# A change to a kernel

A Trainium2 kernel in raw Bass. Each change is traced through the code before it is run; then its result is given, and at the end why.

## The inputs

From the reference program:

~~~python
D_MODEL = 1024
BATCH = 1
SEQ = 256
DEPTH = 2
GRID_W = 64
CTX_LEN = 256
N_MIXERS = 4
N_MOD = 9
BLOCK_Q = 128
ROPE_BASE = 10000.0
EPS = 1e-6
NEG_INF = -1e30
D_FF = 2816
GQA_HEADS = 16
GQA_KV_HEADS = 4
GQA_HEAD_DIM = 64
GQA_WINDOW = 128
DIFF_HEADS = 8
DIFF_HEAD_DIM = 64
HGRN_HEADS = 8
HGRN_KEY_DIM = 128
HGRN_VAL_DIM = D_MODEL // HGRN_HEADS
HGRN_CHUNK = 64
MLA_HEADS = 16
MLA_Q_LORA = 256
MLA_KV_LORA = 256
MLA_NOPE = 64
MLA_ROPE = 32
MLA_V_DIM = 64
RET_HEADS = 4
RET_DK = 128
RET_DV = 128
RET_CHUNK = 128
RET_THETA = 10000.0
DIL_HEADS = 8
DIL_DH = 64
DIL_PATTERNS = ((128, 1), (512, 4), (2048, 16))
DIL_BLOCK = 128
ROPE_THETA = 500000.0
ROT_DIM = DIL_DH // 4
GLA_HEADS = 4
GLA_DK = (D_MODEL // 2) // GLA_HEADS
GLA_DV = D_MODEL // GLA_HEADS
GLA_LOWRANK = 16
GLA_TAU = 16.0
GLA_CHUNK = 64
FFN_HIDDEN = 2816
EVEN_IN = sum(EVEN_SIZES)
EVEN_MIX = RET_HEADS * RET_DV + DIL_HEADS * DIL_DH
GLA_IN = sum(GLA_SIZES)
GLA_MIX = GLA_HEADS * GLA_DV
def setup_inputs(seed=0):
    out = dict(first_inputs(seed))
    for name, value in second_inputs(seed + 1).items():
        if name != "x":
            out[name + "_2"] = value
    return out
def setup_inputs(seed=0):
    import zlib
    import numpy as np
    out = dict(_drawn_inputs(seed))
    spreads = {}
    factors = {'gqa_sinks': 8.0, 'diff_subln_w': 2.794, 'gla_b_a_2': 2.782}
    for name, (base, spread) in spreads.items():
        noise = np.random.default_rng([zlib.crc32(name.encode()), seed]).standard_normal(out[name].shape)
        drawn = base * np.exp(spread * noise) if base else spread * noise
        out[name] = jnp.asarray(drawn.astype(out[name].dtype))
    for name, factor in factors.items():
        out[name] = (out[name] * factor).astype(out[name].dtype)
    return out
~~~

## The kernel

This version passes the check below. Parts that the changes do not touch are left out, as marked.

~~~python
import math
from contextlib import ExitStack
import numpy as np
import concourse.bass as bass
from concourse import mybir
F32 = mybir.dt.float32
F32R = mybir.dt.float32r
U32 = mybir.dt.uint32
ACTF = mybir.ActivationFunctionType
ALU = mybir.AluOpType
AX = mybir.AxisListType
P = 128
S = 256
D = 1024
DT = D // P
FF = 2816
FT = FF // P
KH = FT // 2
NMOD = 9
EPS = 1e-6
NEG = -1e30
H_GQA, KV_GQA, HD = 16, 4, 64
H_DIFF = 8
# ... lines 24 to 31 stand in the diff
    for base in range(0, P, period):
        for block in range(0, dim, 2 * half):
            for j in range(half):
# ... lines 35 to 38 left out
def rope_angles(kind):
    pos = np.arange(S, dtype=np.float32)
    if kind == "axial":
        inv = (10000.0 ** (-np.arange(0, 32, 2, dtype=np.float32) / 32)).astype(np.float32)
        row, col = np.floor(pos / 64), pos % 64
        ang = np.concatenate([row[:, None] * inv, row[:, None] * inv, col[:, None] * inv, col[:, None] * inv], -1)
        return np.tile(ang, (1, 2)).T
    if kind == "ret":
# ... lines 47 to 56 left out
    for kind in ("axial", "ret", "dil"):
# ... lines 58 to 85 left out
    return {k: np.ascontiguousarray(v.astype(v.dtype if v.dtype == np.uint32 else np.float32)) for k, v in c.items()}
COLS = {"norm_w": 48, "final_norm_w": 8, "ada_b": 144, "pre2": 16, "mix2": 16, "post2": 16, "final2": 8,
        "subln": 1, "sinks": 16}
# ... lines 89 to 97 stand in the diff
    with ctx:
        def sem(name):
            return ctx.enter_context(nc.semaphore(name))
        def sb(name, shape, dt=F32, stack=ctx):
            return stack.enter_context(nc.sbuf_tensor(name, shape, dt))
        xT = sb("xT", [P, DT, 2 * S])
        XH = sb("XH", [P, DT, 2 * S], F32R)
        XL = sb("XL", [P, DT, 2 * S], F32R)
        raw = sb("raw", [P, 4, KH, P])
        WH = sb("WH", [P, 4, KH, P], F32R)
        WL = sb("WL", [P, 4, KH, P], F32R)
        mods = sb("mods", [P, 2 * ADA_TILES, 2])
        scaleA = sb("scaleA", [P, 2, 3, DT, 2])
        gates = sb("gates", [P, 2, 3, DT, 2])
        halves = sb("halves", [P, 2, DT])
        cols = sb("cols", [P, N_COLS])
        csil = sb("csil", [P, DT, 2])
        ones_d = sb("ones_d", [P, P])
        ones_e = sb("ones_e", [P, P])
        ones_1 = sb("ones_1", [P, P])
        ident = sb("ident", [P, P])
        sq = sb("sq", [P, 2, 2 * S])
# ... lines 120 to 124 left out
        token = sb("token", [P, 16])
        def arena(*specs):
            stack = ExitStack()
# ... lines 128 to 134 stand in the diff
        rope_t = lambda n: [(f"{n}_cos", [P, S], F32), (f"{n}_sin", [P, S], F32), (f"{n}_rot", [P, P], F32)]
        (g_proj, g_ks, g_vn, g_o, g_mask, g_swap, g_rt, g_nsink, g_cos, g_sin, g_rot, *g_att) = arena(
            ("g_proj", [P, 12, 2 * S], F32), ("g_ks", [P, 2, 2 * S], F32), ("g_vn", [P, 4, 256], F32),
            ("g_o", [P, 4, 1024], F32), ("g_mask", [P, 2, 512], F32), ("g_swap", [P, P], F32), ("g_rt", [P, 2, S], F32),
            ("g_nsink", [P, 16], F32), *rope_t("g"), *att_tiles("g"))
        (d_q, d_kv, d_vn, d_o, d_ss, d_rt, d_lam, d_lw, d_zero, d_cos, d_sin, d_rot, *d_att) = arena(
# ... lines 141 to 143 left out
        (r_proj, r_vn, r_o, l_o, r_rt, r_mask, r_dmask, r_sm, r_cos, r_sin, r_rot, l_cos, l_sin, l_rot, *l_att) = arena(
# ... lines 145 to 147 left out
        (a_proj, a_vn, a_kn, a_o, a_la, a_zm, a_b, a_el, a_st, a_sm, a_sum, a_mask, a_low, a_w2, a_ba,
         a_wr, a_wh, a_wl) = arena(
# ... lines 150 to 154 left out
            ("a_wr", [P, DT, P], F32), ("a_wh", [P, DT, P], F32R), ("a_wl", [P, DT, P], F32R))
        a_eb = a_zm[:, :, :].rearrange("p a (h n) -> p (a h) n", h=2)
        a_en = a_b
# ... lines 158 to 168 stand in the diff
        piece_done = sem("piece_done")
        act_bank = sem("act_bank")
        dve_bank = sem("dve_bank")
# ... lines 172 to 174 left out
        sq_ready = sem("sq_ready")
        sq_sum = sem("sq_sum")
# ... lines 177 to 179 left out
        n_low = sem("n_low")
# ... lines 181 to 185 left out
        def rows(w):
            return w.rearrange("(k p) n -> p k n", p=P)
        gemms = []
        state = {"p0": 0, "e0": 0, "r0": 0, "norms": 0, "hid": 0, "split": 0}
        steps = []
        def add(g):
# ... lines 192 to 195 left out
            else:
                state["e0"] += g.iters
            gemms.append(g)
            steps.append(("gemm", g))
            return g
        def x_in(k, t):
# ... lines 202 to 204 left out
        def norm(t, weight, shift=None, mode="split"):
            n = dict(i=state["norms"], t=t, weight=weight, shift=shift, mode=mode, h0=state["split"],
                     last=gemms[-1] if gemms and steps[-1][0] != "norm" else None)
            state["norms"] += 1
            state["split"] += DT if mode == "split" else 0
            steps.append(("norm", n))
            return n
        def ada_norm(l, n, t):
            return norm(t, lambda k, half: scaleA[:, l, n, k, half:half + 1],
                        lambda k, half: mods[:, l * ADA_TILES + 3 * n * DT + k, half:half + 1])
# ... lines 215 to 224 stand in the diff
            steps.append(("ffn_end", None))
        def proj(n, w, iters, t, dst, col0=0):
            w = rows(w)
            return add(Gemm("proj", iters, DT, t, lambda i, b: w[:, :, bass.ds(i * 512 + (col0 + P * b), P)],
                            x_in, lambda k: (n_low, n["h0"] + k + 1), dst=dst))
        def out_proj(w, t, ready, gate):
            w = rows(w)
            return add(Gemm("res", 2, DT, t, lambda i, b: w[:, :, bass.ds(i * 512 + P * b, P)],
                            x_in, ready, gate=gate))
        gate1 = lambda l, n: (lambda d, half: gates[:, l, n, bass.ds(d, 1), half:half + 1].rearrange("p o h -> p (o h)"))
        gate2 = lambda n: (lambda d, half: halves[:, n, bass.ds(d, 1)])
        mix_out = [sem(f"mix_out{m}") for m in range(4)]
        dil_out = sem("dil_out")
# ... lines 238 to 256 stand in the diff
            ffn(n, S, gate2(0), A["ffn_pre_w_gate_2"][l], A["ffn_pre_w_up_2"][l], A["ffn_pre_w_down_2"][l])
            n = plain_norm("mix2", l)
            if l == 0:
                mixer(2, n, [(A["ab_w_in_2"][0], 7, S, r_proj, 0)], A["ab_w_out_2"][0], S, gate2(1))
            else:
                mixer(3, n, [(A["gla_w_in_2"][0], 6, S, a_proj, 0)], A["gla_w_out_2"][0], S, gate2(1))
            n = plain_norm("post2", l)
            ffn(n, S, gate2(0), A["ffn_post_w_gate_2"][l], A["ffn_post_w_up_2"][l], A["ffn_post_w_down_2"][l])
        plain_norm("final2", 0, "out")
        following = {id(g): nxt for g, nxt in zip(gemms, gemms[1:] + [None])}
        def res_tile(g, i, b):
            return i * 2 + b // 2 if g.k == KH else i * 4 + b
# ... lines 269 to 304 left out
        class Att:
            def __init__(self, name, jobs, tiles, cols_o, onat, sink=False, x0=0, out=None, squares=None):
                self.jobs, (self.s, self.p, self.pt, self.small) = jobs, tiles
                self.cols, self.sink, self.onat, self.x0, self.squares = cols_o, sink, onat, x0, squares
                self.scores = sem(f"{name}_scores")
                self.max = sem(f"{name}_max")
                self.exp = sem(f"{name}_exp")
                self.norm = sem(f"{name}_norm")
                self.turned = sem(f"{name}_turned")
                self.pt_ready = sem(f"{name}_pt_ready")
                self.o_done = sem(f"{name}_o_done")
                self.o_read = sem(f"{name}_o_read")
                self.o_turned = sem(f"{name}_o_turned")
                self.o_high = sem(f"{name}_o_high")
                self.o_free = out
                self.squared = sem(f"{name}_squared")
# ... lines 321 to 363 left out
        class HeadNorm:
            def __init__(self, name, data, chunks, joined, centre, gate, x0, out, scale=None):
                self.data, self.chunks, self.joined, self.centre = data, chunks, joined, centre
                self.gate, self.x0, self.out, self.scale = gate, x0, out, scale
                self.mean = sem(f"{name}_mean")
                self.centred = sem(f"{name}_centred")
                self.squared = sem(f"{name}_squared")
                self.var = sem(f"{name}_var")
                self.root = sem(f"{name}_root")
                self.gated = sem(f"{name}_gated")
                self.high = sem(f"{name}_high")
                self.sig = sem(f"{name}_sig")
# ... lines 376 to 384 left out
        for kind, what in steps:
            if kind == "gemm":
                seen = what
            if kind == "mix":
                last_proj[what] = seen
# ... lines 390 to 397 left out
            total += 16 * len(consts[m])
            tables_at[m] = total
        turn_before_mix = {0: 2, 1: 5, 2: 8, 3: 11}
# ... lines 401 to 416 stand in the diff
                    for b in range(4):
                        if g.p0 > 0 or not isinstance(i, int):
                            sp.wait_ge(split_done, 4 * it + (b - 3))
                        sp.dma_start(raw[:, b, 0:g.k, :], g.src(i, b)).then_inc(raw_ready[b], 16)
                load(0)
                with sp.Fori(1, g.iters) as i:
                    load(i)
        @block.gpsimd
        def _(pool):
            pool.dma_start(cols[:, :], A["cols"]).then_inc(in_loaded, 16)
# ... lines 427 to 433 stand in the diff
                        pool.wait_ge(gs["zero"], 1)
                        pool.dma_start(a_wr[:, :, 0:GLA_R], rows(A["gla_w_in_2"][0])[:, :, 3072:3072 + GLA_R]).then_inc(tables, 16)
                    else:
# ... lines 437 to 461 stand in the diff
                down = g.k == KH
                if g.kind == "res":
                    out = bank[4 + (b // 2 if down else b % 2)]
                    if not down or a == 0:
                        r = g.r0 + (2 * i + b // 2 if down else 4 * i + b)
                        pe.wait_ge(res_done, r + 1)
                else:
                    out = bank[b]
                    pe.wait_ge(dve_bank if a else act_bank, 2 * (g.e0 + i) + (1 + b // 2))
                for k in range(g.k):
                    kk = k + (KH * a if down else 0)
                    if first and (b < 2 if down else b == 0):
                        pe.wait_ge(*g.ready(kk))
                    high, low = g.rhs(kk, g.t)
                    start = k == 0 and (a == 0 or not down)
                    stop = k == g.k - 1 and (a == 1 or not down)
                    o = out[:, 0:g.t]
                    nc.tensor.matmul(o, WH[:, b, k, :], high, start=start, stop=False)
                    nc.tensor.matmul(o, WH[:, b, k, :], low, start=False, stop=False)
                    last = nc.tensor.matmul(o, WL[:, b, k, :], high, start=False, stop=stop)
                last.then_inc(piece_done, 1)
# ... lines 483 to 489 stand in the diff
                for k in range(DT):
                    pe.wait_ge(sq_ready, DT * n["i"] + k + 1)
                    nc.tensor.matmul(bank[6][:, 0:n["t"]], ones_d[:, :], sq[:, k % 2, 0:n["t"]], start=(k == 0),
                                     stop=(k == DT - 1)).then_inc(sq_sum, 1)
            def banks_free(g):
                pe.wait_ge(act_bank, 2 * (g.e0 + g.iters) + 2)
                pe.wait_ge(dve_bank, 2 * (g.e0 + g.iters) + 2)
                pe.wait_ge(res_done, g.r0 + 2)
            def rotate(m):
                for n, (src, tile, rot, _, _) in enumerate(ropes[m]):
                    if n >= 4:
                        pe.wait_ge(rot_read[m], n - 3)
                    nc.tensor.matmul(bank[n % 4][:, 0:S], rot[:, :], src[:, tile, 0:S], start=True,
# ... lines 503 to 582 left out
            def mix1():
# ... lines 584 to 593 left out
                for h in range(H_DIFF):
                    pe.wait_ge(dif_scaled, 1 + h // 4)
                    for t in range(2):
                        c0 = (h % 2) * S + t * P
# ... lines 598 to 624 left out
            def mix3():
# ... lines 626 to 639 left out
                for h in range(H_GLA):
                    for t in range(2):
                        c0 = (h % 2) * S + t * P
# ... lines 643 to 652 left out
                for h in range(H_GLA):
# ... lines 654 to 673 left out
                    for e in range(2):
# ... lines 675 to 678 left out
                        for n in range(1, 4):
                            c0 = e * 256 + n * 64
                            last = nc.tensor.matmul(o[:, c0:c0 + 64], a_st[:, h % 2, n - 1, e * P:(e + 1) * P],
# ... lines 682 to 686 left out
            for kind, what in steps:
                if kind == "gemm":
                    gemm(what)
                elif kind == "norm":
                    norm_sums(what)
                elif kind == "mix":
                    mixes[what]()
        @block.scalar
        def _(act):
            count = [0]
            def link(ins):
                count[0] += 1
# ... lines 699 to 704 stand in the diff
                act.wait_ge(raw_ready[b], (g.p0 // 4 + i) * 16 + 16)
                if g.p0 > 0 or not isinstance(i, int):
                    act.wait_ge(piece_done, q - 3)
# ... lines 708 to 710 left out
            def body(g, i, ahead):
                q = g.p0 + 4 * i
                t = g.t
                for b in range(4):
                    if g.kind == "up" and b % 2 == 0:
                        act.wait_ge(piece_done, q + (b + 1))
                        nc.scalar.activation(sg[:, b // 2, 0:t], bank[b][:, 0:t], ACTF.Silu).then_inc(act_bank, 1)
                    if g.kind == "proj" and b % 2 == 0:
                        act.wait_ge(piece_done, q + (b + 1))
                        nc.scalar.activation(g.dst[:, bass.ds(i * 4 + b, 1), 0:t], bank[b][:, 0:t].rearrange("p (o n) -> p o n", o=1),
                                             ACTF.Copy).then_inc(act_bank, 1)
                    if g.kind == "up" and b == 2:
                        hidden(g, i, 0)
                    if ahead:
                        high(*ahead, b)
                    if g.kind == "up" and b == 3:
                        hidden(g, i, 1)
            def hidden(g, i, half):
                f = 2 * i + half
                act.wait_ge(dve_bank, 2 * (g.e0 + i) + (3 + half))
                nc.scalar.activation(HH[:, bass.ds(f, 1), 0:g.t], hf[:, half:half + 1, 0:g.t], ACTF.Copy).then_inc(hid_high, 1)
            def gemm(g):
# ... lines 733 to 738 left out
                nxt = following[id(g)]
                body(g, g.iters - 1, (nxt, 0) if nxt else None)
            def norm_act(n):
                t = n["t"]
                for k in range(DT):
                    if n["last"]:
                        act.wait_ge(res_done, x_ready(n, k))
                    if k == 0 and not n["last"] and n["i"] > 0:
                        act.wait_ge(n_mul, DT * n["i"])
                    if k >= 2 or n["i"] > 0:
                        act.wait_ge(sq_sum, DT * n["i"] + k - 1)
                    nc.scalar.activation(sq[:, k % 2, 0:t], xT[:, k, 0:t], ACTF.Square).then_inc(sq_ready, 1)
                act.wait_ge(sq_sum, DT * n["i"] + DT)
                nc.scalar.activation(rstd[:, 0:t], bank[6][:, 0:t], ACTF.Sqrt, bias=eps[:, 0:1]).then_inc(n_root, 1)
                if n["mode"] != "split":
                    return
                for k in range(DT):
                    act.wait_ge(n_mul, DT * n["i"] + k + 1)
# ... lines 757 to 763 left out
            def store_v(m):
                for n, (_, dst) in enumerate(v_groups(m)):
                    act.wait_ge(v_turned[m], n + 1)
                    nc.scalar.activation(dst, bank[6 + n % 2][:, :].rearrange("p (g n) -> p g n", g=4), ACTF.Copy).then_inc(v_stored[m], 1)
            def attention(a):
                jobs, n = a.jobs, len(a.jobs)
                for s in range(n + 6):
# ... lines 771 to 792 left out
                    if a.squares is None and s >= 6 and jobs[s - 6]["last"]:
                        o = jobs[s - 6]["o"]
                        act.wait_ge(a.o_turned, o + 1)
                        nc.scalar.activation(XH[:, a.x0 + o, 0:a.cols], bank[1 + 2 * (o % 2)][:, 0:a.cols], ACTF.Copy).then_inc(a.o_high, 1)
            def head_norm(h):
                for c in range(h.chunks):
                    d = h.data[:, 2 * c:2 * c + 2, :]
                    dst = sq[:, c % 2, :].rearrange("p (e n) -> p e n", e=2)
# ... lines 801 to 804 left out
                    nc.scalar.activation(dst, d, ACTF.Square).then_inc(h.squared, 1)
                    if h.gate:
                        src, t0 = h.gate
                        if c >= 2:
                            act.wait_ge(h.gated, c - 1)
                        nc.scalar.activation(sg[:, c % 2, :].rearrange("p (e n) -> p e n", e=2),
                                             src[:, t0 + 2 * c:t0 + 2 * c + 2, :], ACTF.Silu).then_inc(h.sig, 1)
                    act.wait_ge(h.var, c + 1)
                    nc.scalar.activation(tn[:, c % 2, :].rearrange("p (e n) -> p e n", e=2), stat_of(h, 2 + c % 2), ACTF.Sqrt,
                                         bias=eps[:, 0:1]).then_inc(h.root, 1)
# ... lines 815 to 817 left out
            def mix0():
                act.wait_ge(act_bank, 2 * (last_proj[0].e0 + last_proj[0].iters) + 2)
# ... lines 820 to 824 left out
            def mix1():
# ... lines 826 to 830 left out
                nc.scalar.activation(d_ss[:, :], d_ss[:, :], ACTF.Sqrt, scale=1.0 / P, bias=eps[:, 0:1]).then_inc(dif_root, 1)
# ... lines 832 to 842 left out
            def mix3():
# ... lines 844 to 848 left out
                nc.scalar.activation(a_la[:, :, :], a_la[:, :, :], ACTF.Ln, bias=ones_1[:, 0:1]).then_inc(gs["ln"], 1)
# ... lines 850 to 865 left out
            for kind, what in steps:
                if kind == "gemm":
                    gemm(what)
                elif kind == "norm":
                    norm_act(what)
# ... lines 871 to 877 stand in the diff
            act.wait_ge(out_done, 16)
        @block.vector
        def _(dve):
            count = [0]
            def link(ins):
                count[0] += 1
                ins.then_inc(dve_self, 1)
                dve.wait_ge(dve_self, count[0])
            turns = [0]
            def release():
                turns[0] += 1
                nc.vector.memset(token[:, turns[0]:turns[0] + 1], 0.0).then_inc(arena_free, 1)
# ... lines 890 to 896 stand in the diff
            def low(g, i, b):
# ... lines 898 to 923 stand in the diff
            def body(g, i, ahead):
                q, t = g.p0 + 4 * i, g.t
                down = g.k == KH
                for b in range(4):
                    if g.kind == "up":
                        half = b // 2
                        if b % 2:
                            dve.wait_ge(piece_done, q + (b + 1))
                            dve.wait_ge(act_bank, 2 * (g.e0 + i) + (3 + half))
                            dve.wait_ge(hid_low, 2 * i + (g.hid0 + half + 1))
                            nc.vector.tensor_tensor(hf[:, half, 0:t], sg[:, half, 0:t], bank[b][:, 0:t], ALU.mult).then_inc(dve_bank, 1)
                    if g.kind == "proj" and b % 2:
                        dve.wait_ge(piece_done, q + (b + 1))
                        nc.vector.tensor_copy(g.dst[:, bass.ds(i * 4 + b, 1), 0:t],
                                              bank[b][:, 0:t].rearrange("p (o n) -> p o n", o=1)).then_inc(dve_bank, 1)
                    if g.kind == "res" and (b % 2 or not down):
                        dve.wait_ge(piece_done, q + (b + 1))
                        d = res_tile(g, i, b)
                        src = bank[4 + (b // 2 if down else b % 2)]
                        for half in range(t // S):
                            cs = slice(half * S, half * S + S)
                            x = xT[:, bass.ds(d, 1), cs]
                            last = nc.vector.scalar_tensor_tensor(
                                out=x, in0=src[:, cs].rearrange("p (o n) -> p o n", o=1), scalar=g.gate(d, half), in1=x,
                                op0=ALU.mult, op1=ALU.add)
                        last.then_inc(res_done, 1)
                    if g.kind == "up" and b == 2:
                        hidden_low(g, i, 0)
                    if ahead:
                        low(*ahead, b)
                    if g.kind == "up" and b == 3:
                        hidden_low(g, i, 1)
            def hidden_low(g, i, half):
                f = 2 * i + half
                dve.wait_ge(hid_high, g.hid0 + f + 1)
# ... lines 959 to 968 stand in the diff
                link(nc.vector.reciprocal(rstd[:, 0:t], rstd[:, 0:t]))
                def scaled(k):
                    if n["mode"] == "split" and k >= 2:
                        dve.wait_ge(n_low, n["h0"] + k - 1)
                    for half in range(t // S):
                        cs = slice(half * S, half * S + S)
                        dst = tn[:, k % 2, cs] if n["mode"] == "split" else xT[:, k, cs]
                        last = nc.vector.scalar_tensor_tensor(out=dst, in0=xT[:, k, cs], scalar=n["weight"](k, half),
                                                              in1=rstd[:, cs], op0=ALU.mult, op1=ALU.mult)
                    last.then_inc(n_mul, 1)
                def rest(k):
                    dve.wait_ge(n_high, n["h0"] + k + 1)
                    if n["shift"]:
                        for half in range(t // S):
                            cs = slice(half * S, half * S + S)
                            last = nc.vector.scalar_tensor_tensor(
                                out=XL[:, k, cs], in0=tn[:, k % 2, cs], scalar=n["shift"](k, half),
                                in1=XH[:, k, cs].bitcast(F32), op0=ALU.add, op1=ALU.subtract)
                    else:
                        last = nc.vector.tensor_tensor(XL[:, k, 0:t], tn[:, k % 2, 0:t], XH[:, k, 0:t].bitcast(F32), ALU.subtract)
                    last.then_inc(n_low, 1)
# ... lines 990 to 998 left out
            def rotate(m):
                tmp = rope_tmp[m]
                dve.wait_ge(tables, tables_at[m])
                for n, (src, tile, _, cos, sin) in enumerate(ropes[m]):
# ... lines 1003 to 1006 left out
                    nc.vector.tensor_tensor(tmp[:, n % 2, :], bank[n % 4][:, 0:S], sin[:, :], ALU.mult).then_inc(rot_read[m], 1)
                    link(nc.vector.tensor_tensor(x, x, cos[:, :], ALU.mult))
                    nc.vector.tensor_tensor(x, x, tmp[:, n % 2, :], ALU.add).then_inc(roped[m], 1)
            def attention(a):
                jobs, n = a.jobs, len(a.jobs)
                for s in range(n + 7):
                    if 1 <= s <= n:
# ... lines 1014 to 1019 left out
                        else:
# ... lines 1021 to 1024 left out
                            nc.vector.scalar_tensor_tensor(out=a.p[:, (s - 1) % 2, 0:nk], in0=a.logits(s - 1, 1), scalar=sm[:, 5:6],
                                                           in1=a.logits(s - 1, 0), op0=ALU.mult, op1=ALU.add).then_inc(a.norm, 1)
                    if 4 <= s < n + 4:
# ... lines 1028 to 1030 left out
                        nc.vector.tensor_scalar(a.onat[:, j["t"], j["c0"]:j["c0"] + j["width"]], bank[6 + (s - 4) % 2][:, 0:j["width"]],
                                                sm[:, 6:7], None, ALU.mult).then_inc(a.o_read, 1)
                    if s < n:
# ... lines 1034 to 1039 left out
                        for m in range(nm):
# ... lines 1041 to 1044 left out
                            if a.sink:
                                nc.vector.tensor_scalar(sm[:, 0:1], sm[:, 6:7], -HD ** -0.5, g_nsink[:, j["head"]:j["head"] + 1],
                                                        ALU.mult, ALU.min).then_inc(a.max, 1)
                            else:
                                nc.vector.tensor_scalar(sm[:, m:m + 1], sm[:, 6 + m:7 + m], -HD ** -0.5, None, ALU.mult).then_inc(a.max, 1)
                    if a.squares is None and s >= 7 and jobs[s - 7]["last"]:
                        o = jobs[s - 7]["o"]
                        dve.wait_ge(a.o_high, o + 1)
                        nc.vector.tensor_tensor(XL[:, a.x0 + o, 0:a.cols], bank[1 + 2 * (o % 2)][:, 0:a.cols],
                                                XH[:, a.x0 + o, 0:a.cols].bitcast(F32), ALU.subtract).then_inc(a.o_free, 1)
            def head_norm(h):
                for c in range(h.chunks):
# ... lines 1057 to 1063 left out
                    if h.gate:
                        link(nc.vector.tensor_tensor(d, d, r, ALU.mult))
                        dve.wait_ge(h.sig, c + 1)
                        nc.vector.tensor_tensor(d, d, sg[:, c % 2, :].rearrange("p (e n) -> p e n", e=2), ALU.mult).then_inc(h.gated, 1)
                    else:
                        nc.vector.scalar_tensor_tensor(out=d, in0=d, scalar=h.scale[:, 0:1], in1=r, op0=ALU.mult,
                                                       op1=ALU.mult).then_inc(h.gated, 1)
# ... lines 1071 to 1078 left out
            def mix1():
                dve.wait_ge(tables, tables_at[1])
                lp = d_lam[:, :].rearrange("p (a b) -> p a b", b=2)
                nc.vector.tensor_tensor(d_lw[0:64, 8:10], lp[:, :, 0], lp[:, :, 1], ALU.mult).then_inc(lam_prod, 1)
# ... lines 1083 to 1092 left out
                for half in range(2):
                    o = d_o[:, :, half * 512:half * 512 + 512].rearrange("p t (h n) -> p t h n", h=4)
                    inv = d_ss[:, :].rearrange("p (t h o) -> p t h o", t=2, o=1)[:, :, 4 * half:4 * half + 4, :]
                    nc.vector.tensor_tensor(o, o, inv.to_broadcast([P, 2, 4, P]), ALU.mult).then_inc(dif_scaled, 1)
                for i in range(4):
                    dve.wait_ge(dif_high, i + 1)
                    nc.vector.scalar_tensor_tensor(
                        out=XL[:, 2 * i:2 * i + 2, 0:S], in0=bank[i][:, :].rearrange("p (e n) -> p e n", e=2), scalar=d_lw[:, 0:1],
                        in1=XH[:, 2 * i:2 * i + 2, 0:S].bitcast(F32), op0=ALU.mult, op1=ALU.subtract).then_inc(mix_out[1], 2)
            def mix2():
                rotate(2)
                for h in range(H_RET):
# ... lines 1105 to 1107 left out
                    nc.vector.tensor_tensor(r_sm[:, h % 2, :], bank[h % 2][:, 0:384], r_mask[:, h, :], ALU.mult).then_inc(ret_masked, 1)
                head_norm(hn[2])
                attention(dil)
            def mix3():
# ... lines 1112 to 1130 left out
                nc.vector.tensor_tensor(e3, b3[:, :, GLA_C - 1:GLA_C].to_broadcast([P, 16, GLA_C]), b3, ALU.subtract).then_inc(gs["bd"], 1)
                q, k = a_proj[:, 0:4, :], a_proj[:, 4:8, :]
                dve.wait_ge(gs["eb"], 1)
                nc.vector.scalar_tensor_tensor(out=q, in0=q, scalar=P ** -0.5, in1=a_eb[:, :, :], op0=ALU.mult, op1=ALU.mult).then_inc(gs["qt"], 1)
                dve.wait_ge(gs["el"], 1)
                nc.vector.tensor_tensor(a_el[:, :, :], k, a_el[:, :, :], ALU.mult).then_inc(gs["ko"], 1)
                dve.wait_ge(gs["eb"], 2)
                dve.wait_ge(gs["ko"], 1)
                nc.vector.tensor_tensor(k, k, a_en[:, :, :], ALU.mult).then_inc(gs["kt"], 1)
                for h in range(H_GLA):
# ... lines 1141 to 1144 left out
                    for n in range(3):
# ... lines 1146 to 1148 left out
                        else:
                            dve.wait_ge(gs["st"], 3 * h + n)
                            c0 = n * GLA_C + GLA_C - 1
                            nc.vector.scalar_tensor_tensor(out=a_st[:, h % 2, n, :], in0=a_st[:, h % 2, n - 1, :],
                                                           scalar=a_eb[:, h, c0:c0 + 1], in1=bank[2 + n][:, 0:256],
                                                           op0=ALU.mult, op1=ALU.add).then_inc(gs["st"], 1)
                head_norm(hn[3])
            mixes = [mix0, mix1, mix2, mix3]
            for kind, what in steps:
                if kind == "gemm":
                    if what.kind == "proj" and what is last_proj[3]:
                        nc.vector.memset(a_wr[:, :, :], 0.0).then_inc(gs["zero"], 1)
                    gemm(what)
                elif kind == "norm":
                    norm_dve(what)
# ... lines 1164 to 1170 stand in the diff
          "ffn_post_w_gate_2", "ffn_post_w_up_2", "ffn_post_w_down_2"]
def kernel(**inputs):
    import concourse.bacc as bacc
    from concourse.bass_utils import run_bass_kernel_spmd as run
    def col(a):
# ... lines 1176 to 1178 left out
    packed = {"norm_w": col(inputs["norm_w"]), "final_norm_w": col(inputs["final_norm_w"]), "ada_b": col(inputs["ada_b"]),
              "pre2": col(inputs["ffn_pre_norm_2"]), "mix2": col(inputs["mix_norm_2"]), "post2": col(inputs["ffn_post_norm_2"]),
              "final2": col(inputs["final_norm_2"]), "subln": col(inputs["diff_subln_w"]),
              "sinks": np.broadcast_to(np.asarray(inputs["gqa_sinks"]).reshape(1, -1), (P, H_GQA))}
    arrays["cols"] = np.ascontiguousarray(np.concatenate([packed[n] for n in COLS], 1))
    arrays["c_cols"] = np.ascontiguousarray(np.stack([col(inputs["c"]), col(inputs["c_ctx"])], 2))
# ... lines 1185 to 1189 left out
    A = {n: nc.dram_tensor(f"in_{n}", a.shape, mybir.dt.from_np(a.dtype), kind="ExternalInput").ap() for n, a in arrays.items()}
    A["out"] = nc.dram_tensor("out_T", (D, S), F32, kind="ExternalOutput").ap()
# ... lines 1192 to 1194 left out
~~~

## The check

Each version is built for the chip and then run in the instruction-level simulator with its race detector on. The run must end, and the outputs must be finite and agree with the reference within bounds. A version can fail by a data race, a semaphore race, a deadlock, NaN or inf, wrong values, a read of memory that it has not written, or a refusal by the build. The simulator fills memory that was never written with NaN and refuses most reads of bytes that still belong to an earlier tile. The race detector takes semaphore waits and drains, with what follows from them, as order. Queue order serves between TensorE's matmuls and transposes, except in the row-tile case below; on another engine it does not order a compute instruction's write after an earlier compute instruction's read, whatever the distance. It also counts as data races, when nothing orders them, two engines on one PSUM bank and 32-partition quadrant, reads included; two matmuls from different row tiles of one tiling mode into one bank and quadrant; and two Pool instructions in which different Q7 cores both read or both write the same 16 partitions, the cores being counted from each operand's start partition. A wait on an engine's compute instruction covers its earlier compute instructions. Most reads of SBUF or PSUM bytes last written under another tensor's name are refused, padding included.

## Change 1, to the kernel above

~~~diff
--- before.py
+++ after.py
@@ -24,8 +24,7 @@
 LAMBDA_INIT = 0.8 - 0.6 * math.exp(-0.3 * 1)
 H_RET, H_DIL = 4, 8
 H_GLA, GLA_DV, GLA_C, GLA_R = 4, 256, 64, 16
-ADA_SLOTS = 6
-ADA_UNITS = 2 * NMOD * D // 256
+ADA_FIRST = 20
 ADA_TILES = NMOD * DT
 def rope_rotation(dim, half, period):
     r = np.zeros((P, P), np.float32)
@@ -89,9 +88,11 @@
 COL_AT = dict(zip(COLS, np.cumsum([0] + list(COLS.values()))[:-1].tolist()))
 N_COLS = sum(COLS.values())
 class Gemm:
-    def __init__(self, kind, iters, k, t, src, rhs, ready, dst=None, gate=None, hid0=0):
+    def __init__(self, kind, iters, k, t, src, rhs, ready, dst=None, gate=None, hid0=0, ada=None):
         self.kind, self.iters, self.k, self.t, self.src, self.rhs, self.ready = kind, iters, k, t, src, rhs, ready
         self.dst, self.gate, self.hid0 = dst, gate, hid0
+        self.norm_sums = 0
+        self.ada = ada
         self.p0 = self.e0 = self.r0 = 0
 def build(nc, A):
     ctx = ExitStack()
@@ -128,7 +129,8 @@
             got = [sb(n, s, d, stack) for n, s, d in specs]
             stack.close()
             return got
-        (ada_ring,) = arena(("ada_ring", [P, ADA_SLOTS, DT, 256], F32))
+        (ada_first,) = arena(("ada_first", [P, ADA_FIRST // 2, DT, 256], F32))
+        ada_slot = sq[:, :, :].rearrange("p a (k n) -> p (a k) n", n=P)
         HH, HL = arena(("HH", [P, FT, 2 * S], F32R), ("HL", [P, FT, 2 * S], F32R))
         att_tiles = lambda n: [(f"{n}_s", [P, 4, 512], F32), (f"{n}_p", [P, 2, 512], F32),
                                (f"{n}_pt", [P, 2, 512], F32), (f"{n}_small", [P, 64, 8], F32)]
@@ -158,11 +160,11 @@
         bank = [ctx.enter_context(nc.psum_tensor(f"bank{i}", [P, 512], F32)) for i in range(8)]
         in_loaded = sem("in_loaded")
         raw_ready = [sem(f"raw_ready{b}") for b in range(4)]
-        ada_ready = [sem(f"ada_ready{n}") for n in range(ADA_SLOTS)]
+        ada_first_ready = [sem(f"ada_first{n}") for n in range(ADA_FIRST // 2)]
+        ada_ready = sem("ada_ready")
         ada_used = sem("ada_used")
         ada_out = sem("ada_out")
         csil_ready = sem("csil_ready")
-        mods_ready = sem("mods_ready")
         setup_done = sem("setup_done")
         h_done = sem("h_done")
         split_done = sem("split_done")
@@ -215,10 +217,12 @@
         def plain_norm(name, l, mode="split"):
             at = COL_AT[name] + DT * l
             return norm(S, lambda k, half: cols[:, at + k:at + k + 1], None, mode)
-        def ffn(n, t, gate, wg, wu, wd):
+        def ffn(n, t, gate, wg, wu, wd, ada=None):
             wg, wu, wd = rows(wg), rows(wu), rows(wd)
+            first_sums = DT * (n["i"] + 1)
             up = add(Gemm("up", KH, DT, t, lambda i, b: (wg, wu)[b % 2][:, :, bass.ds(i * 256 + b // 2 * P, P)],
-                          x_in, lambda k: (n_low, n["h0"] + k + 1), hid0=state["hid"]))
+                          x_in, lambda k: (n_low, n["h0"] + k + 1), hid0=state["hid"], ada=ada))
+            up.norm_sums = first_sums
             add(Gemm("res", 4, KH, t, lambda i, b: wd[:, KH * (b % 2):KH * (b % 2) + KH, bass.ds(i * 256 + b // 2 * P, P)],
                      hid_in, lambda k: (hid_low, up.hid0 + k + 3), gate=gate))
             state["hid"] += FT
@@ -238,19 +242,20 @@
         mix_ready = [lambda k: (mix_out[0], k + 1), lambda k: (mix_out[1], k + 1),
                      lambda k: (mix_out[2], k + 1) if k < 4 else (dil_out, k - 3), lambda k: (mix_out[3], k + 1)]
         def mixer(m, n, projs, w_out, t, gate):
+            steps.append(("mix_start", m))
             for w, iters, tt, dst, col0 in projs:
                 proj(n, w, iters, tt, dst, col0)
             steps.append(("mix", m))
             out_proj(w_out, t, mix_ready[m], gate)
         for l in range(2):
-            ffn(ada_norm(l, 0, 2 * S), 2 * S, gate1(l, 0), A["ffn_w_gate"][l, 0], A["ffn_w_up"][l, 0], A["ffn_w_down"][l, 0])
+            ffn(ada_norm(l, 0, 2 * S), 2 * S, gate1(l, 0), A["ffn_w_gate"][l, 0], A["ffn_w_up"][l, 0], A["ffn_w_down"][l, 0], ada=(ADA_FIRST, ADA_FIRST + 8 * KH)[l])
             if l == 0:
                 mixer(0, ada_norm(0, 1, 2 * S), [(A["gqa_w_in"][0], 3, 2 * S, g_proj, 0)], A["gqa_w_out"][0], 2 * S, gate1(0, 1))
             else:
                 mixer(1, ada_norm(1, 1, 2 * S), [(A["diff_w_in"][0], 2, S, d_q, 0), (A["diff_w_in"][0], 4, 2 * S, d_kv, 1024)],
                       A["diff_w_out"][0], S, gate1(1, 1))
             t = 2 * S if l == 0 else S
-            ffn(ada_norm(l, 2, t), t, gate1(l, 2), A["ffn_w_gate"][l, 1], A["ffn_w_up"][l, 1], A["ffn_w_down"][l, 1])
+            ffn(ada_norm(l, 2, t), t, gate1(l, 2), A["ffn_w_gate"][l, 1], A["ffn_w_up"][l, 1], A["ffn_w_down"][l, 1], ada=(ADA_FIRST + 4 * KH, None)[l])
         plain_norm("final_norm_w", 0, "replace")
         for l in range(2):
             n = plain_norm("pre2", l)
@@ -401,16 +406,9 @@
         block = ctx.enter_context(nc.Block())
         @block.sync
         def _(sp):
-            ada = A["ada_w"].rearrange("l (k p) n -> p l k n", p=P)
-            for l in range(2):
-                def load_ada(i, first):
-                    for s in range(ADA_SLOTS):
-                        if not first:
-                            sp.wait_ge(ada_used, i * ADA_SLOTS + (l * ADA_UNITS // 2 - ADA_SLOTS + s + 1))
-                        sp.dma_start(ada_ring[:, s], ada[:, l, :, bass.ds(i * (256 * ADA_SLOTS) + 256 * s, 256)]).then_inc(ada_ready[s], 16)
-                load_ada(0, l == 0)
-                with sp.Fori(1, ADA_UNITS // 2 // ADA_SLOTS) as i:
-                    load_ada(i, False)
+            ada = rows(A["ada_w"][0])
+            for u in range(ADA_FIRST // 2):
+                sp.dma_start(ada_first[:, u], ada[:, :, u * 256:(u + 1) * 256]).then_inc(ada_first_ready[u], 16)
             for g in gemms:
                 def load(i):
                     it = g.p0 // 4 + i
@@ -427,7 +425,22 @@
             pool.dma_start(csil[:, :, :], A["c_cols"]).then_inc(in_loaded, 16)
             pool.dma_start(ident[:, :], A["ident"]).then_inc(in_loaded, 16)
             pool.dma_start(xT[:, :, :], A["xT"].rearrange("(k p) n -> p k n", p=P)).then_inc(in_loaded, 16)
-            for m in range(4):
+            def stream_ada(g):
+                pool.wait_ge(sq_sum, g.norm_sums)
+                def load(tile, layer, col):
+                    pool.wait_ge(ada_used, tile)
+                    pool.dma_start(ada_slot[:, :, :], rows(A["ada_w"][layer])[:, :, bass.ds(col, P)]).then_inc(ada_ready, 16)
+                tiles = min(4 * g.iters, 2 * ADA_TILES - g.ada)
+                if g.ada < ADA_TILES < g.ada + tiles:
+                    with pool.Fori(g.ada, ADA_TILES) as n:
+                        load(n, 0, n * P)
+                    with pool.Fori(ADA_TILES, g.ada + tiles) as n:
+                        load(n, 1, n * P - ADA_TILES * P)
+                else:
+                    layer = g.ada // ADA_TILES
+                    with pool.Fori(g.ada, g.ada + tiles) as n:
+                        load(n, layer, n * P - layer * ADA_TILES * P)
+            def load_tables(m):
                 pool.wait_ge(arena_free, turn_before_mix[m])
                 for dst, name in consts[m]:
                     if name is None:
@@ -437,25 +450,33 @@
                         src = A[name]
                         d = dst[tuple([slice(None)] * len(dst.shape))]
                         pool.dma_start(d, src).then_inc(tables, 16)
+            for kind, what in steps:
+                if kind == "gemm" and what.ada is not None:
+                    stream_ada(what)
+                if kind == "mix_start":
+                    load_tables(what)
             pool.wait_ge(tables, tables_at[3])
         @block.tensor
         def _(pe):
             pe.wait_ge(csil_ready, 1)
-            def ada_turn(i, first):
-                for u in range(ADA_SLOTS):
-                    pe.wait_ge(ada_ready[u], 16 * i + 16)
-                    if u % 3 == 0 and not first:
-                        pe.wait_ge(ada_out, 2 * i + (u // 3 - 1))
-                    for half in range(2):
-                        c0 = 2 * (2 * (u % 3) + half)
-                        for k in range(DT):
-                            last = nc.tensor.matmul(bank[6 + u // 3][:, c0:c0 + 2], ada_ring[:, u, k, half * P:(half + 1) * P],
-                                                    csil[:, k, :], start=(k == 0), stop=(k == DT - 1))
-                    last.then_inc(ada_used, 1)
-            ada_turn(0, True)
-            with pe.Fori(1, ADA_UNITS // ADA_SLOTS) as i:
-                ada_turn(i, False)
-            pe.wait_ge(ada_out, ADA_UNITS // 3)
+            pe.wait_ge(setup_done, 1)
+            for u in range(ADA_FIRST // 2):
+                pe.wait_ge(ada_first_ready[u], 16)
+                for half in range(2):
+                    c0 = 2 * (2 * u + half)
+                    for k in range(DT):
+                        last = nc.tensor.matmul(bank[7][:, c0:c0 + 2], ada_first[:, u, k, half * P:(half + 1) * P],
+                                                csil[:, k, :], start=(k == 0), stop=(k == DT - 1))
+            last.then_inc(ada_used, ADA_FIRST)
+            def ada_piece(g, i, b):
+                n = 4 * i + (g.ada + b)
+                pe.wait_ge(ada_ready, n * 16 - 16 * (ADA_FIRST - 1))
+                if b == 0:
+                    pe.wait_ge(ada_out, i + g.ada // 4)
+                for k in range(DT):
+                    last = nc.tensor.matmul(bank[7][:, 2 * b:2 * b + 2], ada_slot[:, k, :], csil[:, k, :],
+                                            start=(k == 0), stop=(k == DT - 1))
+                last.then_inc(ada_used, 1)
             def piece(g, i, b, first):
                 a = b % 2
                 pe.wait_ge(split_done, g.p0 + 4 * i + (b + 1))
@@ -483,7 +504,15 @@
             def gemm(g):
                 for b in range(4):
                     piece(g, 0, b, True)
-                with pe.Fori(1, g.iters) as i:
+                    if g.ada is not None:
+                        ada_piece(g, 0, b)
+                whole = g.iters if g.ada is None else min(g.iters, (2 * ADA_TILES - g.ada) // 4)
+                with pe.Fori(1, whole) as i:
+                    for b in range(4):
+                        piece(g, i, b, False)
+                        if g.ada is not None:
+                            ada_piece(g, i, b)
+                for i in range(whole, g.iters):
                     for b in range(4):
                         piece(g, i, b, False)
             def norm_sums(n):
@@ -699,6 +728,7 @@
                 ins.then_inc(act_self, 1)
                 act.wait_ge(act_self, count[0])
             act.wait_ge(in_loaded, 64)
+            act.wait_ge(setup_done, 1)
             nc.scalar.activation(csil[:, :, :], csil[:, :, :], ACTF.Silu).then_inc(csil_ready, 1)
             def high(g, i, b):
                 q = g.p0 + 4 * i + b
@@ -871,7 +901,7 @@
                 elif kind == "mix":
                     mixes[what]()
                     turn[0] += 1
-                else:
+                elif kind == "ffn_end":
                     turn[0] += 1
             act.wait_ge(n_mul, DT * state["norms"])
             act.dma_start(A["out"].rearrange("(k p) n -> p k n", p=P), xT[:, :, 0:S]).then_inc(out_done, 16)
@@ -890,7 +920,7 @@
             nc.vector.memset(ones_d[:, :], 1.0 / D)
             nc.vector.memset(ones_1[:, :], 1.0)
             nc.vector.memset(eps[:, :], EPS).then_inc(hid_low, 2)
-            nc.vector.memset(ones_e[:, :], 1.0 / P)
+            nc.vector.memset(ones_e[:, :], 1.0 / P).then_inc(setup_done, 1)
             nc.vector.memset(halves[:, 0, :], 0.5).then_inc(dve_bank, 2)
             nc.vector.memset(halves[:, 1, :], 1.0).then_inc(res_done, 2)
             nc.vector.memset(token[:, 0:1], 0.0).then_inc(act_bank, 2)
@@ -898,26 +928,28 @@
                 dve.wait_ge(h_done, g.p0 + 4 * i + (b + 1))
                 nc.vector.tensor_tensor(WL[:, b, 0:g.k, :], raw[:, b, 0:g.k, :], WH[:, b, 0:g.k, :].bitcast(F32),
                                         ALU.subtract).then_inc(split_done, 1)
+            ab = COL_AT["ada_b"]
+            def ada_store(tile0, tiles):
+                bias = cols[:, bass.ds(tile0 + ab, tiles)].rearrange("p (n o) -> p n o", o=1).to_broadcast([P, tiles, 2])
+                nc.vector.tensor_tensor(mods[:, bass.ds(tile0, tiles), :], bank[7][:, 0:2 * tiles].rearrange("p (n o) -> p n o", o=2),
+                                        bias, ALU.add).then_inc(ada_out, tiles // 4)
+            def derive(t0, t1):
+                dve.wait_ge(ada_out, t1 // 4)
+                for l in range(2):
+                    for n in range(3):
+                        m0 = l * ADA_TILES + 3 * n * DT
+                        if t0 < m0 + 2 * DT <= t1:
+                            w0 = COL_AT["norm_w"] + (3 * l + n) * DT
+                            w = cols[:, w0:w0 + DT].rearrange("p (n o) -> p n o", o=1).to_broadcast([P, DT, 2])
+                            link(nc.vector.scalar_tensor_tensor(out=scaleA[:, l, n], in0=mods[:, m0 + DT:m0 + 2 * DT, :], scalar=1.0,
+                                                                in1=w, op0=ALU.add, op1=ALU.mult))
+                        if t0 < m0 + 3 * DT <= t1:
+                            link(nc.vector.tensor_scalar(gates[:, l, n], mods[:, m0 + 2 * DT:m0 + 3 * DT, :],
+                                                         1.0 if n == 1 else 0.5, None, ALU.mult))
             dve.wait_ge(in_loaded, 64)
-            ab = COL_AT["ada_b"]
-            with dve.Fori(0, ADA_UNITS // ADA_SLOTS) as i:
-                for half in range(2):
-                    dve.wait_ge(ada_used, i * ADA_SLOTS + 3 * half + 3)
-                    bias = cols[:, bass.ds(i * 12 + (ab + 6 * half), 6)].rearrange("p (n o) -> p n o", o=1).to_broadcast([P, 6, 2])
-                    nc.vector.tensor_tensor(mods[:, bass.ds(i * 12 + 6 * half, 6), :],
-                                            bank[6 + half][:, 0:12].rearrange("p (n o) -> p n o", o=2), bias, ALU.add).then_inc(ada_out, 1)
-            dve.wait_ge(ada_out, ADA_UNITS // 3)
-            for l in range(2):
-                for n in range(3):
-                    m0 = l * ADA_TILES + 3 * n * DT
-                    w0 = COL_AT["norm_w"] + (3 * l + n) * DT
-                    w = cols[:, w0:w0 + DT].rearrange("p (n o) -> p n o", o=1).to_broadcast([P, DT, 2])
-                    nc.vector.scalar_tensor_tensor(out=scaleA[:, l, n], in0=mods[:, m0 + DT:m0 + 2 * DT, :], scalar=1.0, in1=w,
-                                                   op0=ALU.add, op1=ALU.mult)
-                    last = nc.vector.tensor_scalar(gates[:, l, n], mods[:, m0 + 2 * DT:m0 + 3 * DT, :], 1.0 if n == 1 else 0.5,
-                                                   None, ALU.mult)
-            last.then_inc(mods_ready, 1)
-            dve.wait_ge(mods_ready, 1)
+            dve.wait_ge(ada_used, ADA_FIRST)
+            ada_store(0, ADA_FIRST)
+            derive(0, ADA_FIRST)
             release()
             for b in range(4):
                 low(gemms[0], 0, b)
@@ -959,10 +991,25 @@
                 nc.vector.tensor_tensor(HL[:, bass.ds(f, 1), 0:g.t], hf[:, half:half + 1, 0:g.t],
                                         HH[:, bass.ds(f, 1), 0:g.t].bitcast(F32), ALU.subtract).then_inc(hid_low, 1)
             def gemm(g):
-                with dve.Fori(0, g.iters - 1) as i:
+                nxt = following[id(g)]
+                if g.ada is None:
+                    with dve.Fori(0, g.iters - 1) as i:
+                        body(g, i, (g, i + 1))
+                    body(g, g.iters - 1, (nxt, 0) if nxt else None)
+                    return
+                def store(i):
+                    dve.wait_ge(ada_used, 4 * i + (g.ada + 4))
+                    ada_store(i * 4 + g.ada, 4)
+                whole = min(g.iters, (2 * ADA_TILES - g.ada) // 4)
+                with dve.Fori(0, min(whole, g.iters - 1)) as i:
                     body(g, i, (g, i + 1))
-                nxt = following[id(g)]
-                body(g, g.iters - 1, (nxt, 0) if nxt else None)
+                    store(i)
+                for i in range(whole, g.iters - 1):
+                    body(g, i, (g, i + 1))
+                body(g, g.iters - 1, (nxt, 0))
+                if whole == g.iters:
+                    store(g.iters - 1)
+                derive(g.ada, g.ada + 4 * whole)
             def norm_dve(n):
                 t, i0 = n["t"], DT * n["i"]
                 dve.wait_ge(n_root, n["i"] + 1)
@@ -1164,7 +1211,7 @@
                 elif kind == "mix":
                     mixes[what]()
                     release()
-                else:
+                elif kind == "ffn_end":
                     release()
 _FIXED = ["ffn_w_gate", "ffn_w_up", "ffn_w_down", "gqa_w_in", "gqa_w_out", "diff_w_in", "diff_w_out", "ada_w",
           "ffn_pre_w_gate_2", "ffn_pre_w_up_2", "ffn_pre_w_down_2", "ab_w_in_2", "ab_w_out_2", "gla_w_in_2", "gla_w_out_2",
~~~

### Trace

1. The hunks in order.
- Constants: ADA_FIRST=20 replaces slots and units.
- Gemm gains `norm_sums` and `ada`.
- The arena tensor becomes `ada_first` [P,10,8,256], and `ada_slot` is a view of `sq`.
- Semaphores: ten `ada_first_ready` and one `ada_ready`; `mods_ready` goes.
- `ffn` takes `ada`; `mixer` appends a `mix_start` step.
- SP loads only the first 20 tiles.
- Pool interleaves `stream_ada` with `load_tables`.
- PE computes 20 tiles into bank 7, then one `ada_piece` after each up piece.
- ACT and PE wait on `setup_done`, which the `ones_e` memset now increments.
- DVE gains `ada_store`, `derive` and a split loop in `gemm`.
- ACT and DVE change `else` to `elif kind == "ffn_end"`.

2. Space. `ada_first` takes 10*8*256*4 = 81920 bytes. `HH` and `HL`, laid in the same arena, take 2*22*512*4 = 90112. The arena maximum is not raised. Semaphores grow by four (7 removed, 11 added), and the full total is not printed.

3. Tile ranges. KH=11, so an up gemm handles 44 tiles. Starts are 20, 64 (20+4*11) and 108 (20+8*11), for l=0 first, l=0 second, l=1 first. The ranges are 20..63, 64..107, and 108..143 with `tiles = min(44, 36)`. All 144 tiles are covered once. Pool columns: the first stays in layer 0. The second has 64<72<108, so it splits at 72 and subtracts 9216 in layer 1. The third has layer 108//72=1, and its last column is 143*128-9216=9088, ending at 9216. In bounds.

4. Is each modulation value derived before use? Scale ends are 16, 40, 64, 88, 112, 136, and gate ends 24, 48, 72, 96, 120, 144. `derive(0,20)` gives scale (0,0), enough for norm 0, whose shift is tiles 0..7. `derive(20,64)` gives gate (0,0) before the down gemm on the same queue, then scale and gate (0,1) and scale (0,2), whose end 64 satisfies `<= t1`. `derive(64,108)` gives gate (0,2), scale and gate (1,0). The third gives the rest, before `ada_norm(1,1)`. Every half-open interval catches its end exactly once.

5. Same-engine visibility on DVE. The Trainium skill (VectorE) says the DRAIN does not make a read-after-write safe. `derive` begins with `dve.wait_ge(ada_out, t1 // 4)`: 5, 16, 27, 36. Increments are 5, then 11, 11 and 9, cumulatively 5, 16, 27, 36. Each derived write passes through `link`, which waits. ACT, if it reads mods as a shift in the omitted lines, has first waited on `n_mul`, which DVE issues later.

6. The slot in `sq`. The view "p a (k n) -> p (a k) n" has a stride 512 and k stride 128 with 4 values, so it merges to [P,8,128]. Can Pool overwrite squares that PE still reads? `pool.wait_ge(sq_sum, g.norm_sums)` waits for DT*(i+1), all sums of that norm, and each sum followed its `sq_ready`. Then for tile n, `pool.wait_ge(ada_used, tile)`: n=20 needs 20, given by `last.then_inc(ada_used, ADA_FIRST)`; n=21 needs PE to have used tile 20. PE waits 16*n-304: 16 at n=20, 720 at n=64, 1424 at n=108, 1984 at n=143. Exactly that many DMAs have been issued, one in flight at a time, so no later DMA can fill the count.

7. Who writes `sq` next? The next norm's ACT Square waits `res_done` of the down gemm's tile. DVE reached that after `piece_done` for a down piece, which PE issued after all ada pieces. PE had waited on `ada_ready`, so the DMA write is ordered also. No Square or head norm runs inside an up gemm.

8. Bank 7. The first 20 tiles use columns 0..39, each group closed before the next. `start=True` clears bits, not data, so earlier columns survive. PE's streamed block at i=0 waits `ada_out` 5, at i=1 waits 6, at i=10 waits 15; `store(i)` gives 6+i. At 64 the wait is 16, and at 108 it is 27. DVE reads after `ada_used` 4i+ada+4. So PE and DVE never share the bank. Up pieces use banks 0..3, down uses 4 and 5, sums use 6.

9. Bank 7 around the mixers. Does a mixer's transpose meet the last store? Down pieces wait on `res_done` values which DVE gives after `store(10)`, so PE is past it. Conversely, before the second stream, the attention reads of bank 7 on DVE precede the mix outputs that the out projection awaits. ACT's `store_v` reads precede ACT's `o_high`, which DVE waits on before `o_free`. PE waits inside the mixer are partly left out, but this chain stands in printed lines for the attention.

10. Loops with `whole`. For 20: min(11,31)=11; DVE runs Fori 0..9, an empty range(11,10), body(10), store(10). PE runs 0, then 1..10. For 108: whole=9; PE runs 0, 1..8 with ada, then 9 and 10 plain. DVE runs 0..8 with stores, body 9, body 10, no store, and derives to 144. Both sides produce 36 tiles.

11. Deadlock? DVE's body(i) looks ahead with low(i+1,b), which needs ACT's high and the SP load, and those need pieces and splits of iteration i. PE's ada_piece(i+1,0) needs store(i), which needs ada pieces of i only. Pool needs `ada_used` only. In the last body, low of the down gemm needs up pieces, while PE can still finish its ada piece (10,3). No cycle appears. Pool's step order is also that of the others: stream, `load_tables(0)` on arena_free 2, and so on. Mix 3's wait on gs["zero"] comes before DVE's `last_proj[3]` gemm, with no earlier demand on Pool.

12. Arena turns. The initial release is 1, ffn_end 2, mix 3, two ffn_end 5; this matches `turn_before_mix` {0:2, 1:5}. `mix_start` must not count, and both `elif kind == "ffn_end"` lines see to that. Before the first release DVE waited `ada_used` 20, so PE has left `ada_first`. ACT's arena wait stands in omitted, unchanged lines. The norm test `steps[-1][0] != "norm"` is unaffected, since a gemm always stands between.

13. The removed global PE wait on `ada_out` used to order the constant memsets before PE and ACT. Now `ones_d`, `ones_1` and `eps` precede `ones_e` on DVE, whose `setup_done` both engines await. `halves` and `token` are used on DVE, far later and after waits.

14. Legality. Each `ada_store` has one PSUM input and one SBUF input with fp32 output. DMA reaches only SBUF. Matmul operands are fp32 SBUF, with two output columns. The increments of 20 and 5 are larger than those seen before; the Trainium skill says compute semaphores go by 1, yet printed code uses 2 on memsets. This is a small residual doubt about the build.

15. Weighing: no fault was found. The riskiest new access is the Pool DMA into `sq`, closed by `pool.wait_ge(sq_sum, g.norm_sums)` before and by the `res_done` wait after. Residual risk lies in bank 7 inside omitted mixer lines and in large increments. The forecast is a pass.

Verdict before the run: it passes the check (chance of passing: 87 in 100).

### Result

The version passed the check.

## Why change 1 passed

A near version failed with a data race:

~~~text
RaceCondition: Single-core race (core 0)
READ(ones_d) without proper synchronization with prior op WRITE(ones_d) which is DVE instruction #1, but this READ is only synchronized with DVE instructions through #0.
Prior Instruction I-13025 : DVE Memset out=[dt.float32@ones_d_set:[[128, 128], [1, 128]]] mode=Const constant=981467136 
Current Instruction I-1340 :  PE Matmult wait:S[sq_ready]>=1 out=[dt.float32@bank6_set:[[512, 128], [1, 512]]] in=[dt.float32@sq_set:[[1024, 128], [1, 512]], dt.float32@ones_d_set:[[128, 128], [1, 128]]] start_tensor_calc=True stop_tensor_calc=False tile_size=(128, 128) tile_position=(0, 0)  update:S[sq_sum]++1
~~~

From that version to this one:

~~~diff
--- before.py
+++ after.py
@@ -25,5 +25,5 @@
 H_RET, H_DIL = 4, 8
 H_GLA, GLA_DV, GLA_C, GLA_R = 4, 256, 64, 16
-ADA_FIRST = 16
+ADA_FIRST = 20
 ADA_TILES = NMOD * DT
 def rope_rotation(dim, half, period):
@@ -460,4 +460,5 @@
         def _(pe):
             pe.wait_ge(csil_ready, 1)
+            pe.wait_ge(setup_done, 1)
             for u in range(ADA_FIRST // 2):
                 pe.wait_ge(ada_first_ready[u], 16)
@@ -728,4 +729,5 @@
                 act.wait_ge(act_self, count[0])
             act.wait_ge(in_loaded, 64)
+            act.wait_ge(setup_done, 1)
             nc.scalar.activation(csil[:, :, :], csil[:, :, :], ACTF.Silu).then_inc(csil_ready, 1)
             def high(g, i, b):
@@ -919,5 +921,5 @@
             nc.vector.memset(ones_1[:, :], 1.0)
             nc.vector.memset(eps[:, :], EPS).then_inc(hid_low, 2)
-            nc.vector.memset(ones_e[:, :], 1.0 / P)
+            nc.vector.memset(ones_e[:, :], 1.0 / P).then_inc(setup_done, 1)
             nc.vector.memset(halves[:, 0, :], 0.5).then_inc(dve_bank, 2)
             nc.vector.memset(halves[:, 1, :], 1.0).then_inc(res_done, 2)
@@ -1003,4 +1005,6 @@
                     body(g, i, (g, i + 1))
                     store(i)
+                for i in range(whole, g.iters - 1):
+                    body(g, i, (g, i + 1))
                 body(g, g.iters - 1, (nxt, 0))
                 if whole == g.iters:
~~~

The easiest place to break was the start. The old prologue made PE wait on `ada_out` from DVE before the first norm, and that also ordered DVE's constant memsets. Removing it leaves no such wait.

In the near version PE waited only on `csil_ready` and the weight loads. ACT had only `in_loaded` and `raw_ready`, and its first Square has no `n["last"]` to wait on. The message names the pair: the PE Matmult (I-1340), waiting on `sq_ready`, reads `ones_d` while DVE's Memset (I-13025) is unordered with it.

In this version `nc.vector.memset(ones_e[:, :], 1.0 / P).then_inc(setup_done, 1)` follows the memsets of `ones_d`, `ones_1` and `eps`, and both PE and ACT execute `wait_ge(setup_done, 1)`. The check's text gives the rule: a wait on an engine's compute instruction covers its earlier compute instructions.

`ADA_FIRST` matters too. With 20, the first stream ends at tile 64, exactly the end of scale (0,2), which the third norm reads. With 16 it would end at 60 and `derive(16, 60)` would skip that scale (not run on its own). With 20 the last stream has 9 whole trips of 11, so `for i in range(whole, g.iters - 1)` supplies body 9.

On a chip. No chip run of this version is shown, and a pass in the simulator leaves that open.

The trace in hindsight. The forecast was right. Step 13 decided it: it saw that the removed wait had ordered the constants and closed this with `setup_done`. Steps 4 and 10 closed the tile bounds and the extra trips.

Step 9, "Down pieces wait on `res_done` values which DVE gives after `store(10)`", is false for i=0: those waits, `g.r0` + 1 and + 2, are already met. It holds from i=1, `g.r0` + 3.
Step 11, "Pool needs `ada_used` only", is false: Pool also waits on `sq_sum` and `arena_free`. Its "needs ada pieces of i only" is too narrow as well: `store(i)` follows `body(g, i, (g, i + 1))` in DVE's queue, so it also stands behind that body's waits; those need pieces of i and the loads and `high` of i+1, and no cycle follows.
Step 1, "one `ada_piece` after each up piece", is too wide: up gemms with `ada` None have none, nor do the last two trips of the third stream.
Step 12, "a gemm always stands between", is false: the `final_norm_w` norm is followed directly by `pre2`; `mix_start` still touches neither.

Steps 9 and 12 rested partly on left-out lines. The pass settles the increments of 20 and 5 for build and simulator.

To carry over. When a prologue wait is removed or narrowed, list the constants it also ordered for other engines, and find for each one's first reader on each of those engines a wait that covers that memset.
